# A change to a kernel

A Trainium2 kernel in raw Bass. Each change is traced through the code before it is run; then its result is given, and at the end why.

## The inputs

From the reference program:

~~~python
D_MODEL = 1024
BATCH = 1
SEQ = 128
DEPTH = 2
DEC_BATCH = 1
DEC_SEQ = 512
PAST_LEN = 256
GRID_W = 64
EPS = 1e-6
ROPE_THETA = 10000.0
BLOCK = 128
N_BRANCH = 3
A_HEADS = 8
A_NOPE = 64
A_ROPE = 32
A_QK = A_NOPE + A_ROPE
A_V = 64
Q_LORA = 384
KV_LORA = 256
B_GROUPS = 8
B_WIDTH = 512
B_CHUNK = 128
C_HEADS = 8
C_KV_HEADS = 2
C_GROUP = C_HEADS // C_KV_HEADS
C_HEAD_DIM = 64
WINDOW = 128
P_HEADS = 8
N_KEYS = 128
N_EXPERTS = N_KEYS * N_KEYS
P_QDIM = 256
P_TOPK = 16
TOKEN_BLOCK = 128
IN_SIZES = (Q_LORA, KV_LORA, A_ROPE, 2 * B_WIDTH, C_HEADS * C_HEAD_DIM,
            C_KV_HEADS * C_HEAD_DIM, C_KV_HEADS * C_HEAD_DIM, N_BRANCH * D_MODEL)
IN_DIM = sum(IN_SIZES)
IN_OFFSETS = tuple(sum(IN_SIZES[:i + 1]) for i in range(len(IN_SIZES) - 1))
kernel_name = 'hybrid_diffusion_prefix_trunk_step'
~~~

The reference program's inputs, by name, type and shape:

~~~text
x_prompt: float32 [1, 128, 1024]
x_sample: float32 [1, 512, 1024]
c: float32 [1, 1024]
cache_mla_ckv: float32 [1, 2, 256, 256]
cache_mla_krope: float32 [1, 2, 256, 32]
cache_swa_k: float32 [1, 2, 256, 2, 64]
cache_swa_v: float32 [1, 2, 256, 2, 64]
c_ctx: float32 [1024]
w_mod: float32 [2, 1024, 6144]
b_mod: float32 [2, 6144]
g_attn_norm: float32 [2, 1024]
w_in: float32 [2, 1024, 5536]
g_q_lora: float32 [2, 384]
w_uq: float32 [2, 384, 768]
g_kv_lora: float32 [2, 256]
w_ukv: float32 [2, 256, 1024]
g_qk_a_q: float32 [2, 96]
g_qk_a_k: float32 [2, 96]
w_o_a: float32 [2, 512, 1024]
g_v_b: float32 [2, 512]
w_s_b: float32 [2, 8, 128, 128]
b_s_b: float32 [2, 8, 128]
w_o_b: float32 [2, 512, 1024]
g_qk_c_q: float32 [2, 64]
g_qk_c_k: float32 [2, 64]
sink_c: float32 [2, 8]
w_o_c: float32 [2, 512, 1024]
w_out: float32 [2, 1024, 1024]
g_ffn_norm: float32 [2, 1024]
w_pq: float32 [2, 1024, 2048]
peer_keys: float32 [2, 8, 2, 128, 128]
peer_u: float32 [2, 16384, 1024]
peer_v: float32 [2, 16384, 1024]
~~~

## The kernel

This version passes the check below. Parts that the changes do not touch are left out, as marked.

~~~python
from contextlib import ExitStack
import concourse.bass as bass
from concourse import mybir
ALU = mybir.AluOpType
ACT = mybir.ActivationFunctionType
AX = mybir.AxisListType
F32 = mybir.dt.float32
U32 = mybir.dt.uint32
P = 128
D = 1024
L = 2
NT = 5
NKT = NT + 2
DK = D // P
EPS = 1e-6
H = 8
NOPE, ROPE, AQK = 64, 32, 96
QL, KVL = 384, 256
CD, CKV = 64, 2
TOPK = 16
NEXP = 128 * 128
SLOTS = H * TOPK
NEG = -1e30
LOW = -3.0e38
GAINS = {}
_at = 0
for _n, _s in (("kv", KVL), ("q", QL), ("qa", AQK), ("ka", AQK), ("v", 512), ("qc", CD), ("kc", CD), ("sink", H)):
    GAINS[_n] = (_at, _s)
    _at += _s
NG = _at
UNIT = 2048
NU = 5
UNITS = ([(("mod", b, k), 2048) for b in range(12) for k in range(2)]
         + [(("kv", 0, k), 4 * 288) for k in range(2)]
         + [(("cq", 0, k), 4 * 384) for k in range(2)]
         + [(("ukv", 0, 0), 2048)]
# ... lines 37 to 45 stand in the diff
UNO = {}
_at = 0
for _i, (_n, _s) in enumerate(UNITS):
# ... lines 49 to 69 stand in the diff
        if u < n:
# ... lines 71 to 79 left out
    s += [("oT", NT - 1, j) for j in range(2)]
    for bc in range(6):
        for i in range(NT):
# ... lines 83 to 94 stand in the diff
PAIR_NO = {s: j for j, s in enumerate(PAIRS)}
NB1, NB2 = 2, 3
LAST_USE = {}
for _n in UNO:
    LAST_USE[_n] = {"mod": lambda b: ("mod", b), "kv": lambda b: ("kv", 4), "cq": lambda b: ("cq", 4),
                    "ukv": lambda b: ("ukv", NKT - 1, 1), "u": lambda b: ("u", 4), "uq": lambda b: ("uq", 4, 1),
                    "v": lambda b: ("v", 4), "ws": lambda b: ("vm", 4), "qc": lambda b: ("qc", 4),
                    "kc": lambda b: ("kc", 4), "gate": lambda b: ("p", b, 4), "proj": lambda b: ("p", b, 4),
                    "out": lambda b: ("o", 4, 1), "pq": lambda b: ("pq", 2 * b + 1)}[_n[0]](_n[1])
# ... lines 104 to 110 stand in the diff
    NORM_AT[_k] = (_i, _at, _c, _w)
# ... lines 112 to 120 left out
RING = 8
GRP = 2
BODY = 32
TURNS = SLOTS // BODY
# ... lines 125 to 129 left out
        self.sem, self.layer = sem, layer
    def at(self, l, n):
        return l * self.layer + n
def build(nc, ins, outs):
    with ExitStack() as ctx:
        sb = lambda n, s, d=F32: ctx.enter_context(nc.sbuf_tensor(n, s, d))
        def signal(name, layer):
            return Signal(ctx.enter_context(nc.semaphore(name)), layer)
# ... lines 138 to 140 left out
        big = sb("big", [P, 7168 + 3584])
        arena = sb("arena", [P, NU * UNIT + NT * D + 6240])
        sq = sb("sq", [P, D])
# ... lines 144 to 148 left out
        gains = sb("gains", [P, NG])
        bs = sb("bs", [P, H])
        cond = sb("cond", [P, DK, 2])
# ... lines 152 to 158 left out
        hT = arena[:, NU * UNIT:NU * UNIT + NT * D].rearrange("p (k t) -> p k t", k=DK)
        S0 = NU * UNIT + NT * D
        scr = lambda a, n: arena[:, S0 + a:S0 + a + n]
        hbuf = [scr(0, D), scr(D, D)]
# ... lines 163 to 168 left out
        vb = [scr(512 * i, 512) for i in range(NT)]
        kcb = [scr(2560 + 128 * i, 128) for i in range(NT)]
# ... lines 171 to 175 left out
        mT = [scr(1024 + D * r, D) for r in range(2)]
        kaT = big[0:AQK, 0:7168].rearrange("p (h t) -> p h t", h=H)
        va = big[:, 7168:].rearrange("p (t n) -> p t n", t=NKT)
        merged = big[:, 0:NT * D].rearrange("p (t n) -> p t n", t=NT)
# ... lines 180 to 185 stand in the diff
        g2 = kcv[:, 0:2048].rearrange("p (s n) -> p s n", s=2)
        modrow = z[0:2, :, :].rearrange("p t n -> p (t n)")[:, 0:6144]
        zflat = z[:, :, :].rearrange("p t n -> p (t n)")
        h2 = zflat[:, 0:NT * D].rearrange("p (t n) -> p t n", t=NT)
        keys = zflat[:, 5120:7168].rearrange("p (q n) -> p q n", q=16)
        oT = [z[:, i, 0:1536].rearrange("p (k t) -> p k t", k=12) for i in range(NT)]
# ... lines 192 to 194 left out
        sc4 = scr(T0 + 512, 512)
# ... lines 196 to 207 left out
        gnext = scr(T0 + 2048, BODY)
# ... lines 209 to 219 left out
        modd = nc.dram_tensor("mod_rows", [2, 6144], F32, kind="Internal").ap()
        def uses(n, total, b):
            return (total - b + n - 1) // n
        x_in = signal("x_in", 0)
        const_in = signal("const_in", 0)
        cond_in = signal("cond_in", 0)
# ... lines 226 to 229 left out
        w_land = [signal(f"w_land{r}", 16 * uses(NU, len(UNITS), r)) for r in range(NU)]
        one_full = signal("one_full", len(ONES))
# ... lines 232 to 239 stand in the diff
        ss_ready = signal("ss_ready", len(NORMS))
        mid_ready = signal("mid_ready", len(NORMS))
        rstd_ready = signal("rstd_ready", len(NORMS))
        h_ready = signal("h_ready", 2 * NT)
        hT_ready = signal("hT_ready", 2 * NT)
# ... lines 245 to 254 left out
        qa_in = signal("qa_in", 2 * NT)
        qa_ready = signal("qa_ready", NT)
        v_in = signal("v_in", NT)
        v_ready = signal("v_ready", NT)
        ob_ready = signal("ob_ready", NT)
        qc_in = signal("qc_in", NT)
        qc_ready = signal("qc_ready", NT)
        kc_in = signal("kc_in", NT)
# ... lines 263 to 265 left out
        kv_stored = signal("kv_stored", 32)
# ... lines 267 to 273 left out
        sg_ready = signal("sg_ready", 6 * NT)
# ... lines 275 to 280 stand in the diff
        ce_ready = signal("ce_ready", NT * TURNS + 1)
        half_ready = signal("half_ready", 2 * NT * TURNS + 1)
        g_land = [signal(f"g_land{r}", 16 * NT * SLOTS // RING) for r in range(RING)]
# ... lines 284 to 287 left out
        slot_used = signal("slot_used", NT * SLOTS + RING)
# ... lines 289 to 292 left out
        def alone(eng):
            eng.sem_inc(waits_passed.sem, 1)
        def unit_ap(l, n):
            _, at, size = UNO[n]
            row = ins["weights"][bass.ds(l, 1), at:at + P * size]
            return row.rearrange("a (p n) -> (a p) n", p=P)
        def unit_in(name, k, shape):
            i, _, size = UNO[name]
# ... lines 301 to 303 left out
        def pair_of(step):
            return pair[PAIR_NO[step] % NB2]
# ... lines 306 to 314 stand in the diff
                        last = LAST_USE[UNITS[n - NU][0]]
                        if last in ONE_NO:
                            sp.wait_ge(one_full.sem, one_full.at(l, ONE_NO[last] + 1))
# ... lines 318 to 323 left out
                sp.wait_ge(layer_end.sem, layer_end.at(l, 5))
                alone(sp)
            for i in range(NT):
                dst = outs["y_prompt"][0] if i == 0 else outs["y_sample"][0, (i - 1) * P:i * P, :]
                sp.dma_start(dst, x[:, i, :]).then_inc(y_stored.sem, 16)
# ... lines 329 to 334 stand in the diff
            nc.gpsimd.memset(base[:], 0.0).then_inc(const_ready.sem, 1)
            pool.wait_ge(const_ready.sem, 1)
            alone(pool)
            with pool.Fori(0, L) as l:
                for e, (key, cols, width) in enumerate(NORMS):
                    _, at, _, _ = NORM_AT[key]
                    pool.wait_ge(ss_ready.sem, ss_ready.at(l, e + 1))
                    alone(pool)
                    nc.gpsimd.tensor_scalar(ss[:, at:at + cols], ss[:, at:at + cols], 1.0 / width, EPS,
                                            ALU.mult, ALU.add).then_inc(mid_ready.sem, 1)
                    pool.wait_ge(mid_ready.sem, mid_ready.at(l, e + 1))
# ... lines 346 to 353 stand in the diff
                            if s % HALF == 0:
                                pool.wait_ge(half_ready.sem, l * half_ready.layer + t * 2 + (2 * i * TURNS + s // HALF + 1))
                            pool.wait_ge(slot_used.sem, l * slot_used.layer + t * BODY + (i * SLOTS + s + 1))
# ... lines 357 to 365 left out
        def _(pe):
            MM = nc.tensor.matmul
# ... lines 368 to 371 left out
            with pe.Fori(0, L) as l:
                landed = set()
                def unit(name, k):
                    n = UNO[name][0]
                    if name not in landed:
                        landed.add(name)
                        pe.wait_ge(w_land[n % NU].sem, w_land[n % NU].at(l, 16 * (n // NU + 1)))
                    return unit_in(name, 0, k)
# ... lines 380 to 384 left out
                for step in STEPS:
                    kind, i = step[0], step[1]
                    if step in ONE_NO:
# ... lines 388 to 390 left out
                        dst = one_of(step)
                    elif step in PAIR_NO:
# ... lines 393 to 395 left out
                        dst = pair_of(step)
                    if kind == "mod":
                        for k in range(DK):
                            w = unit(("mod", i, k // 4), 4)
                            last = MM(dst[0:2, :], cond[:, k, :], w[:, k % 4, :], start=k == 0, stop=k == DK - 1)
# ... lines 401 to 406 stand in the diff
                            last = TR(dst[:, k * P:(k + 1) * P], src[:, k * P:(k + 1) * P], ident[:])
                        last.then_inc(pair_full.sem, 1)
                    elif kind in ("kv", "cq", "u", "v", "qc", "kc"):
                        if kind == "kv":
                            pe.wait_ge(hT_ready.sem, hT_ready.at(l, i + 1))
# ... lines 412 to 551 left out
                    elif kind == "pq":
# ... lines 553 to 564 stand in the diff
                    i, half = divmod(n, 2)
                    if n >= NB2:
                        pe.wait_ge(scores_ready.sem, scores_ready.at(l, n - NB2 + 1))
                    for q in range(8):
# ... lines 569 to 575 stand in the diff
                        pe.wait_ge(acc_used.sem, acc_used.at(l, i - 1))
# ... lines 577 to 591 left out
                pe.wait_ge(layer_end.sem, layer_end.at(l, 5))
# ... lines 593 to 602 stand in the diff
                row = lambda name: ins[name][bass.ds(l, 1)]
                act.dma_start(gains[:], row("gains").partition_broadcast(P).rearrange("p a n -> p (a n)")).then_inc(layer_in.sem, 16)
                act.dma_start(modrow, row("b_mod").partition_broadcast(2).rearrange("p a n -> p (a n)")).then_inc(layer_in.sem, 16)
                act.dma_start(bs[:], row("b_s").rearrange("a p n -> (a p) n")).then_inc(layer_in.sem, 16)
                act.dma_start(kcT[:, :, NT * P:], row("ctx_kT").rearrange("a p g t -> (a p) g t")).then_inc(layer_in.sem, 16)
# ... lines 608 to 614 stand in the diff
                        act.dma_start(rows[:, s, a, :], modd[s:s + 1, c * D:(c + 1) * D].partition_broadcast(P).rearrange("p a n -> p (a n)")).then_inc(rows_in.sem, 16)
                for step in STEPS:
                    kind, i = step[0], step[1]
                    if step in ONE_NO:
                        full, j, src = one_full, ONE_NO[step], one_of(step)
                        freed = one_free[j % NB1]
                    elif step in PAIR_NO:
                        full, j, src = pair_full, PAIR_NO[step], pair_of(step)
                        freed = pair_free[j % NB2]
                    if kind == "hT":
                        phase, i = step[1:]
                        act.wait_ge(full.sem, full.at(l, j + 1))
                        A(hT[:, :, i * P:(i + 1) * P], src.rearrange("p (k t) -> p k t", k=DK), ACT.Copy).then_inc(freed.sem, 1)
                        act.drain().then_inc(hT_ready.sem, 1)
                        if step == ("hT", 0, NT - 1):
# ... lines 630 to 635 stand in the diff
                        act.drain().then_inc(ready.sem, 1)
                        if step == ("cq", NT - 1):
# ... lines 638 to 643 stand in the diff
                        act.drain().then_inc(ckvT_ready.sem, 1)
                    elif kind == "ukv":
                        act.wait_ge(full.sem, full.at(l, j + 1))
                        if step[2] == 0:
                            if i >= 2:
                                act.wait_ge(pair_full.sem, pair_full.at(l, PAIR_NO[("kaT", i - 2)] + 1))
# ... lines 650 to 676 left out
                    elif kind == "kc":
# ... lines 678 to 680 left out
                        act.drain().then_inc(kc_in.sem, 1)
                    elif kind == "kcT":
                        act.wait_ge(full.sem, full.at(l, j + 1))
                        A(kcT[:, :, i * P:(i + 1) * P], src[0:CD, 0:256].rearrange("p (g t) -> p g t", g=CKV), ACT.Copy).then_inc(freed.sem, 1)
                        act.drain().then_inc(kcT_ready.sem, 1)
# ... lines 686 to 693 stand in the diff
                        A(qTb[i % 2][0:w, :], src[0:w, :], ACT.Copy).then_inc(freed.sem, 1)
# ... lines 695 to 700 stand in the diff
                        A(pb[i % 2][:, 0:n], src[:, 0:n], ACT.Exp, bias=negm[:, i:i + 1], accum_out=rsum[:, i:i + 1]).then_inc(freed.sem, 1)
                        act.drain().then_inc(exp_ready.sem, 1)
                    elif kind == "oT":
                        n = 8 if step[2] == 0 else 4
                        act.wait_ge(full.sem, full.at(l, j + 1))
# ... lines 706 to 711 stand in the diff
                    elif kind == "g":
                        n = i * NT + step[2]
                        act.wait_ge(full.sem, full.at(l, j + 1))
# ... lines 715 to 718 left out
                    elif kind == "mT":
                        act.wait_ge(full.sem, full.at(l, j + 1))
                        if i >= 2:
# ... lines 722 to 744 stand in the diff
                            n = i * SLOTS // GRP + g
                            if g < NGRP:
                                act.wait_ge(dots_ready.sem, l * dots_ready.layer + t * NGRP + (n + 1))
                                A(gel[:, g * GRP:(g + 1) * GRP], dots[:, g * GRP:(g + 1) * GRP], ACT.Gelu_apprx_tanh).then_inc(gel_ready.sem, 1)
# ... lines 749 to 759 left out
        def _(dve):
            V = nc.vector
            TT, TS, STT = V.tensor_tensor, V.tensor_scalar, V.scalar_tensor_tensor
# ... lines 763 to 769 stand in the diff
                def gain(name, heads):
                    a, n = GAINS[name]
                    return gains[:, a:a + n].unsqueeze(1).to_broadcast([P, heads, n])
                def stat(key):
                    e, at, cols, _ = NORM_AT[key]
                    return e, ss[:, at:at + cols], rstd[:, at:at + cols]
                def squares(key, src, width):
                    e, s, _ = stat(key)
                    V.tensor_tensor_reduce(out=sq[:, 0:width], in0=src, in1=src, scale=1.0, scalar=0.0,
                                           op0=ALU.mult, op1=ALU.add, accum_out=s).then_inc(ss_ready.sem, 1)
                def head_squares(key, src3, heads, n):
                    e, s, _ = stat(key)
                    t = sq[:, 0:heads * n].rearrange("p (h n) -> p h n", h=heads)
                    TT(t, src3, src3, ALU.mult)
                    dve.drain()
                    V.tensor_reduce(s, t, AX.X, ALU.add).then_inc(ss_ready.sem, 1)
                def wait_rstd(key):
                    e, _, r = stat(key)
                    dve.wait_ge(rstd_ready.sem, rstd_ready.at(l, e + 1))
                    return r
                def head_norm(key, src3, heads, n, gname):
                    r = wait_rstd(key)
                    TT(src3, src3, r.unsqueeze(2).to_broadcast([P, heads, n]), ALU.mult)
                    dve.drain()
                    TT(src3, src3, gain(gname, heads), ALU.mult)
                    dve.drain()
                def rotate(src3, heads, half, tile, at):
                    c = rope[:, tile - 1, at:at + half].unsqueeze(1).to_broadcast([P, heads, half])
                    s = rope[:, tile - 1, at + half:at + 2 * half].unsqueeze(1).to_broadcast([P, heads, half])
                    a, b = src3[:, :, 0:half], src3[:, :, half:2 * half]
                    t = sq[:, 0:2 * heads * half].rearrange("p (e h n) -> p e h n", e=2, h=heads)
                    TT(t[:, 0], a, s, ALU.mult)
                    TT(t[:, 1], b, s, ALU.mult)
                    dve.drain()
                    TT(a, a, c, ALU.mult)
                    TT(b, b, c, ALU.mult)
                    dve.drain()
# ... lines 807 to 833 stand in the diff
                    TS(gains[:, a:a + n], gains[:, a:a + n], float(d) ** -0.5, None, ALU.mult)
                for b in range(12):
                    j = ONE_NO[("mod", b)]
# ... lines 837 to 844 stand in the diff
                    dve.drain()
                a, n = GAINS["kv"]
# ... lines 847 to 857 left out
                for i in range(NKT):
                    k3 = kbuf[i % 2].rearrange("p (h n) -> p h n", h=H)
# ... lines 860 to 868 left out
                    head_squares(("ka", i), k3, H, AQK)
                    head_norm(("ka", i), k3, H, AQK, "ka")
# ... lines 871 to 895 stand in the diff
                    dve.wait_ge(one_full.sem, one_full.at(l, j + 1))
                    t = sq[:, 0:512].rearrange("p (g n) -> p g n", g=H)
                    TT(t, one_of(("vm", i)).rearrange("p (g n) -> p g n", g=H), bs[:].unsqueeze(2).to_broadcast([P, H, 64]), ALU.add).then_inc(one_free[j % NB1].sem, 1)
                    dve.drain()
# ... lines 900 to 926 stand in the diff
                        n = len(unit_keys(i)) * P + i % (2 * H) // H
                        dve.wait_ge(pair_full.sem, pair_full.at(l, PAIR_NO[step] + 1))
                        V.tensor_reduce(negm[:, i:i + 1], pair_of(step)[:, 0:n], AX.X, ALU.max, negate=True).then_inc(max_ready.sem, 1)
# ... lines 930 to 944 left out
                            dve.wait_ge(pair_full.sem, pair_full.at(l, PAIR_NO[("oT", t - 1, 1)] + 1))
                        TT(otok[:, 512 * m:512 * (m + 1)].rearrange("p (h n) -> p h n", h=H),
                           one[m].rearrange("p (h n) -> p h n", h=H), r.unsqueeze(2).to_broadcast([P, H, 64]), ALU.mult).then_inc(o_moved.sem, 1)
                    elif kind == "p":
# ... lines 949 to 958 left out
                        else:
                            TT(sq[:, 0:512], one_of(step), sg[n % 2], ALU.mult).then_inc(one_free[j % NB1].sem, 1)
                            dve.drain()
                            TT(m, m, sq[:, 0:512], ALU.add).then_inc(merge_done.sem, 1)
                            dve.drain()
                    elif kind == "o":
                        c = step[2]
# ... lines 966 to 978 stand in the diff
                    TS(iota[:, w:2 * w], iota[:, 0:w], float(w), None, ALU.add)
                    dve.drain()
                def top16(vals, inds, src, tmp):
# ... lines 982 to 986 left out
                    V.max(vals[:, 8:16], tmp)
# ... lines 988 to 994 stand in the diff
                        top16(v16[:, q * 16:(q + 1) * 16], i16[:, q * 16:(q + 1) * 16], sc4[:, q * P:(q + 1) * P], tmpk[q % 2][:, 0:P])
                    dve.drain()
# ... lines 997 to 1033 left out
                def refill(half):
                    a, b = half * HALF, (half + 1) * HALF
# ... lines 1036 to 1049 stand in the diff
                        refill(1)
                        for g in range(NGRP + 1):
# ... lines 1052 to 1088 left out
    def unit(l, name):
        kind, b, k = name
        blocks = lambda w: w.reshape(-1, P, w.shape[1]).transpose(1, 0, 2)
        w_in = a["w_in"][l]
        first = {"cq": (0, 384), "kv": (384, 672), "u": (672, 1184), "v": (1184, 1696), "qc": (1696, 2208), "kc": (2208, 2464)}
        if kind in first:
            lo, hi = first[kind]
            return blocks(w_in[512 * k:512 * (k + 1), lo:hi])
        if kind == "mod":
            return blocks(a["w_mod"][l][512 * k:512 * (k + 1), 512 * b:512 * (b + 1)])
        if kind == "gate":
            return blocks(w_in[512 * k:512 * (k + 1), 2464 + 512 * b:2464 + 512 * (b + 1)])
        if kind == "proj":
            w = a[("w_o_a", "w_o_b", "w_o_c")[b // 2]][l]
            return blocks(w[:, 512 * (b % 2):512 * (b % 2 + 1)])
        if kind == "out":
            return blocks(a["w_out"][l][512 * k:512 * (k + 1), 512 * b:512 * (b + 1)])
        if kind == "ukv":
            w = a["w_ukv"][l].reshape(KVL, H, 2, 64).transpose(0, 2, 1, 3).reshape(KVL, D)
            return blocks(w)
        if kind == "uq":
            return blocks(a["w_uq"][l][:, 384 * k:384 * (k + 1)])
        if kind == "ws":
            return a["w_s_b"][l].transpose(2, 0, 1)
        if kind == "pq":
            w = a["w_pq"][l][:, 256 * b:256 * (b + 1)].reshape(DK, P, 2, P)
            return w.transpose(1, 2, 0, 3)
# ... lines 1116 to 1118 left out
        for name, (_, at, size) in UNO.items():
# ... lines 1120 to 1131 left out
    cond = np.concatenate([a["c_ctx"][None], a["c"]], axis=0)
# ... lines 1133 to 1140 left out
    row, col = (pos // 64).astype(np.float32), (pos % 64).astype(np.float32)
# ... lines 1142 to 1153 left out
def kernel(**inputs):
# ... lines 1155 to 1158 left out
    ins = {n: nc.dram_tensor(f"in_{n}", v.shape, mybir.dt.from_np(v.dtype), kind="ExternalInput").ap() for n, v in arrays.items()}
    outs = {n: nc.dram_tensor(f"out_{n}", s, F32, kind="ExternalOutput").ap() for n, s in _OUTS.items()}
# ... lines 1161 to 1163 left out
~~~

## The check

Each version is built for the chip and then run in the instruction-level simulator with its race detector on. The run must end, and the outputs must be finite and agree with the reference within bounds. A version can fail by a data race, a semaphore race, a deadlock, NaN or inf, wrong values, a read of memory that it has not written, or a refusal by the build. The simulator fills memory that was never written with NaN and refuses most reads of bytes that still belong to an earlier tile. The race detector takes semaphore waits and drains, with what follows from them, as order. Queue order serves between TensorE's matmuls and transposes, except in the row-tile case below; on another engine it does not order a compute instruction's write after an earlier compute instruction's read, whatever the distance. It also counts as data races, when nothing orders them, two engines on one PSUM bank and 32-partition quadrant, reads included; two matmuls from different row tiles of one tiling mode into one bank and quadrant; and two Pool instructions in which different Q7 cores both read or both write the same 16 partitions, the cores being counted from each operand's start partition. A wait on an engine's compute instruction covers its earlier compute instructions. Most reads of SBUF or PSUM bytes last written under another tensor's name are refused, padding included.

## Change 1, to the kernel above

~~~diff
--- before.py
+++ after.py
@@ -37,9 +37,9 @@
          + [(("u", 0, k), 2048) for k in range(2)]
          + [(("uq", 0, k), 3 * 384) for k in range(2)]
          + [(("v", 0, k), 2048) for k in range(2)]
+         + [(("kc", 0, k), 1024) for k in range(2)]
          + [(("ws", 0, 0), 1024)]
          + [(("qc", 0, k), 2048) for k in range(2)]
-         + [(("kc", 0, k), 1024) for k in range(2)]
          + [((n, 2 * b + c, k), 2048) for b in range(3) for c in range(2) for n, k in (("gate", 0), ("gate", 1), ("proj", 0))]
          + [(("out", c, k), 2048) for c in range(2) for k in range(2)]
          + [(("pq", q, 0), 2048) for q in range(8)])
@@ -49,21 +49,24 @@
     UNO[_n] = (_i, _at, _s)
     _at += P * _s
 WTOTAL = _at
+HEAD = 12 - NT
 def tensor_steps():
-    s = [("mod", b) for b in range(12)]
-    s += [("hT", 0, i) for i in range(NT)]
+    s = []
+    for b in range(12):
+        s += [("mod", b)]
+        s += [("hT", 0, b - HEAD)] if b >= HEAD else []
     s += [("kv", i) for i in range(NT)] + [("cq", i) for i in range(NT)]
     for i in range(NKT):
         s += [("ckvT", i)] if i < NT else []
         s += [("ukv", i, 0), ("ukv", i, 1)]
         s += [("kaT", i - 1)] if i else []
+        s += [("u", i)] if i < NT else [("cqT", i - NT), ("uq", i - NT, 0), ("uq", i - NT, 1)]
     s += [("kaT", NKT - 1)]
-    s += [("u", i) for i in range(NT)]
-    for i in range(NT):
+    for i in range(NKT - NT, NT):
         s += [("cqT", i), ("uq", i, 0), ("uq", i, 1)]
-    s += [("v", i) for i in range(NT)]
+    s += [("v", i) for i in range(NT)] + [("kc", i) for i in range(NT)]
     s += [("vm", i) for i in range(NT)]
-    s += [("qc", i) for i in range(NT)] + [("kc", i) for i in range(NT)] + [("kcT", i) for i in range(NT)]
+    s += [("qc", i) for i in range(NT)] + [("kcT", i) for i in range(NT)]
     n = 2 * H * NT
     s += [("qT", 0)]
     for u in range(n + 2):
@@ -83,12 +86,15 @@
             s += [("g", bc, i), ("p", bc, i)]
     for i in range(NT):
         s += [("mT", i), ("o", i, 0), ("o", i, 1)]
-    s += [("hT", 1, i) for i in range(NT)]
-    s += [("pq", q) for q in range(16)]
+        s += [("hT", 1, i - 1)] if i else []
+    s += [("hT", 1, NT - 1)]
+    for q in range(16):
+        s += [("pq", q)]
+        s += [("sc", 0)] if q == 4 else []
     return s
 STEPS = tensor_steps()
 ONE = ("mod", "kv", "cq", "ukv", "u", "uq", "v", "vm", "qc", "kc", "g", "p", "o")
-TWO = ("hT", "ckvT", "kaT", "cqT", "kcT", "qT", "s", "PT", "oT", "mT", "pq")
+TWO = ("hT", "ckvT", "kaT", "cqT", "kcT", "qT", "s", "PT", "oT", "mT", "pq", "sc")
 ONES = [s for s in STEPS if s[0] in ONE]
 PAIRS = [s for s in STEPS if s[0] in TWO]
 ONE_NO = {s: j for j, s in enumerate(ONES)}
@@ -104,7 +110,8 @@
 NORMS = ([(("n", 0), NT, D)] + [(("ckv", i), 1, KVL) for i in range(NT)] + [(("cq", i), 1, QL) for i in range(NT)]
          + [(("ka", i), H, AQK) for i in range(NKT)] + [(("qa", i), H, AQK) for i in range(NT)]
          + [(("v", i), 1, 512) for i in range(NT)]
-         + [(("qc", i), H, CD) for i in range(NT)] + [(("kc", i), CKV, CD) for i in range(NT)] + [(("n", 1), NT, D)])
+         + [(("kc", i), CKV, CD) for i in range(NT)] + [(("qc", i), H, CD) for i in range(NT)]
+         + [(("n", 1, i), 1, D) for i in range(NT)])
 NORM_AT = {}
 _at = 0
 for _i, (_k, _c, _w) in enumerate(NORMS):
@@ -180,6 +187,9 @@
         g1 = big[:, 5120:7168].rearrange("p (s n) -> p s n", s=2)
         rows = big[:, 0:4096].rearrange("p (s a n) -> p s a n", s=2, a=2)
         grow = big[:, 4096:5120]
+        scale2 = big[:, 7168:9216].rearrange("p (s n) -> p s n", s=2)
+        grow2 = big[:, 9216:10240]
+        shift2 = scr(3072, 2 * D).rearrange("p (s n) -> p s n", s=2)
         pqT = big[:, 0:16 * NT * P].rearrange("p (t q n) -> p t q n", t=NT, q=16)
         kcT = kcv[0:CD, 0:1792].rearrange("p (g t) -> p g t", g=CKV)
         vc = kcv[:, 1792:2688].rearrange("p (t n) -> p t n", t=NKT)
@@ -232,8 +242,8 @@
         one_free = [signal(f"one_free{b}", uses(NB1, len(ONES), b)) for b in range(NB1)]
         pair_full = signal("pair_full", len(PAIRS))
         pair_free = [signal(f"pair_free{b}", uses(NB2, len(PAIRS), b)) for b in range(NB2)]
-        mod_stored = signal("mod_stored", 16)
-        mod_ready = signal("mod_ready", 1)
+        mod_stored = signal("mod_stored", 32)
+        mod_ready = signal("mod_ready", 2)
         rows_in = signal("rows_in", 2 * 16 * 5)
         gates_in = signal("gates_in", 16 * 4)
         keys_in = signal("keys_in", 16)
@@ -275,6 +285,7 @@
         merge_done = signal("merge_done", 6 * NT)
         mT_ready = signal("mT_ready", NT)
         pq_ready = signal("pq_ready", 16)
+        first_scores = signal("first_scores", 1)
         scores_full = signal("scores_full", 2 * NT)
         scores_ready = signal("scores_ready", 2 * NT)
         cv_ready = signal("cv_ready", NT * TURNS + 1)
@@ -306,9 +317,6 @@
         block = ctx.enter_context(nc.Block())
         @block.sync
         def _(sp):
-            for i in range(NT):
-                src = ins["x_prompt"][0] if i == 0 else ins["x_sample"][0, (i - 1) * P:i * P, :]
-                sp.dma_start(x[:, i, :], src).then_inc(x_in.sem, 16)
             with sp.Fori(0, L) as l:
                 for n, (name, size) in enumerate(UNITS):
                     if n >= NU:
@@ -329,6 +337,9 @@
             sp.wait_ge(y_stored.sem, 16 * NT)
         @block.gpsimd
         def _(pool):
+            for i in range(NT):
+                src = ins["x_prompt"][0] if i == 0 else ins["x_sample"][0, (i - 1) * P:i * P, :]
+                pool.dma_start(x[:, i, :], src).then_inc(x_in.sem, 16)
             nc.gpsimd.memset(zeros[:], 0.0)
             nc.gpsimd.memset(mhalf[:], -0.5)
             nc.gpsimd.memset(ones[:], 1.0)
@@ -346,8 +357,6 @@
                     alone(pool)
                     nc.gpsimd.tensor_tensor(rstd[:, at:at + cols], ss[:, at:at + cols],
                                             mhalf[:].to_broadcast([P, cols]), ALU.pow).then_inc(rstd_ready.sem, 1)
-                pool.wait_ge(pair_full.sem, pair_full.at(l, len(PAIRS)))
-                alone(pool)
                 for i in range(NT):
                     with pool.Fori(0, TURNS) as t:
                         for s in range(BODY):
@@ -401,6 +410,13 @@
                         last.then_inc(one_full.sem, 1)
                     elif kind == "hT":
                         phase, i = step[1:]
+                        if (phase, i) == (1, NT - 1):
+                            j = PAIR_NO[("pq", 0)]
+                            pe.wait_ge(pair_free[j % NB2].sem, pair_free[j % NB2].at(l, j // NB2))
+                            pe.wait_ge(hT_ready.sem, hT_ready.at(l, 2 * NT - 1))
+                            w = unit(("pq", 0, 0), 16)
+                            for k in range(DK):
+                                MM(pair_of(("pq", 0))[:, 0:512], w[:, k, :], hT[:, k, 0:512], start=k == 0, stop=k == DK - 1)
                         pe.wait_ge(h_ready.sem, h_ready.at(l, phase * NT + i + 1))
                         src = h2[:, i, :] if phase else hbuf[i % 2]
                         for k in range(DK):
@@ -553,12 +569,20 @@
                         if i == 0:
                             pe.wait_ge(hT_ready.sem, hT_ready.at(l, 2 * NT))
                         w = unit(("pq", i // 2, 0), 16)
-                        for a, b in ((0, 512), (512, NT * P)):
+                        for a, b in ((0, 512), (512, NT * P))[i == 0:]:
                             for k in range(DK):
                                 last = MM(dst[:, a:b], w[:, i % 2 * 8 + k, :], hT[:, k, a:b], start=k == 0, stop=k == DK - 1)
                         last.then_inc(pair_full.sem, 1)
+                        if i % 2 and i // 2 >= 8 - NU:
+                            r = i // 2 - (8 - NU)
+                            pe.drain().then_inc(slot_used.sem, 1 if r < NU - 1 else RING - (NU - 1))
+                    elif kind == "sc":
+                        pe.wait_ge(pq_ready.sem, pq_ready.at(l, 4))
+                        pe.wait_ge(keys_in.sem, keys_in.at(l, 16))
+                        for q in range(4):
+                            last = MM(dst[:, q * P:(q + 1) * P], pqT[:, 0, q, :], keys[:, q, :], start=True, stop=True)
+                        last.then_inc(pair_full.sem, 1)
                 pe.wait_ge(pq_ready.sem, pq_ready.at(l, 16))
-                pe.wait_ge(keys_in.sem, keys_in.at(l, 16))
                 for b in range(NB2):
                     pe.wait_ge(pair_free[b].sem, pair_free[b].at(l, pair_free[b].layer))
                 for n in range(2 * NT):
@@ -569,7 +593,6 @@
                         last = MM(pair[n % NB2][:, q * P:(q + 1) * P], pqT[:, i, 8 * half + q, :], keys[:, 8 * half + q, :], start=True, stop=True)
                     last.then_inc(scores_full.sem, 1)
                 pe.wait_ge(scores_ready.sem, scores_ready.at(l, 2 * NT))
-                pe.drain().then_inc(slot_used.sem, RING)
                 for i in range(NT):
                     a = acc[i % 2]
                     if i >= 2:
@@ -593,10 +616,10 @@
         @block.scalar
         def _(act):
             A = nc.scalar.activation
+            act.dma_start(cond[:], ins["cond"]).then_inc(cond_in.sem, 16)
             act.dma_start(ident[:], ins["ident"]).then_inc(const_in.sem, 16)
             act.dma_start(mask[:], ins["mask"]).then_inc(const_in.sem, 16)
             act.dma_start(rope[:], ins["rope"]).then_inc(const_in.sem, 16)
-            act.dma_start(cond[:], ins["cond"]).then_inc(cond_in.sem, 16)
             act.wait_ge(cond_in.sem, 16)
             A(sq[:, 0:2 * DK], cond[:].rearrange("p k s -> p (k s)"), ACT.Sigmoid).then_inc(cond_ready.sem, 1)
             with act.Fori(0, L) as l:
@@ -608,7 +631,7 @@
                 act.dma_start(vc[:, NT:, :], row("ctx_v").rearrange("a p t n -> (a p) t n")).then_inc(layer_in.sem, 16)
                 act.dma_start(grow, row("g_norm")[:, 0:D].partition_broadcast(P).rearrange("p a n -> p (a n)")).then_inc(rows_in.sem, 16)
                 act.wait_ge(mod_ready.sem, mod_ready.at(l, 1))
-                act.dma_start(modd, modrow).then_inc(mod_stored.sem, 16)
+                act.dma_start(modd[:, 0:2 * D], modrow[:, 0:2 * D]).then_inc(mod_stored.sem, 16)
                 act.wait_ge(mod_stored.sem, mod_stored.at(l, 16))
                 for s in range(2):
                     for a, c in ((0, 1), (1, 0)):
@@ -630,6 +653,9 @@
                             act.dma_start(ckvT_ctx, row("ctx_ckvT").rearrange("a p k t -> (a p) k t")).then_inc(layer_in.sem, 16)
                             act.dma_start(kr_ctx, row("ctx_kr").rearrange("a p n -> (a p) n")).then_inc(layer_in.sem, 16)
                     elif kind in ("kv", "cq", "qc"):
+                        if step == ("kv", 0):
+                            act.wait_ge(mod_ready.sem, mod_ready.at(l, 2))
+                            act.dma_start(modd[:, 2 * D:], modrow[:, 2 * D:]).then_inc(mod_stored.sem, 16)
                         dst, ready = {"kv": (z0[i], z0_ready), "cq": (zq[i], zq_ready), "qc": (z[:, i, 512:1024], qc_in)}[kind]
                         act.wait_ge(full.sem, full.at(l, j + 1))
                         A(dst, src[:, 0:dst.shape[1]], ACT.Copy).then_inc(freed.sem, 1)
@@ -638,6 +664,7 @@
                             act.wait_ge(ckv_ready.sem, ckv_ready.at(l, 1))
                             act.dma_start(outs["new_mla_ckv"][0, bass.ds(l, 1)].rearrange("a p n -> (a p) n"), z0[0][:, 0:KVL]).then_inc(latents_stored.sem, 16)
                             act.dma_start(outs["new_mla_krope"][0, bass.ds(l, 1)].rearrange("a p n -> (a p) n"), z0[0][:, KVL:288]).then_inc(latents_stored.sem, 16)
+                            act.wait_ge(mod_stored.sem, mod_stored.at(l, 32))
                     elif kind == "ckvT":
                         act.wait_ge(full.sem, full.at(l, j + 1))
                         A(latT[i % 2][:, 0:256], src[:, 0:256], ACT.Copy).then_inc(freed.sem, 1)
@@ -686,8 +713,6 @@
                         if i == 0:
                             act.dma_start(outs["new_swa_k"][0, bass.ds(l, 1)].rearrange("a p g n -> (a p) (g n)"), kcb[0]).then_inc(kv_stored.sem, 16)
                             act.dma_start(outs["new_swa_v"][0, bass.ds(l, 1)].rearrange("a p g n -> (a p) (g n)"), vc[:, 0, :]).then_inc(kv_stored.sem, 16)
-                        if i == NT - 1:
-                            act.wait_ge(kv_stored.sem, kv_stored.at(l, 32))
                     elif kind == "qT":
                         w = AQK if i % 2 == 0 else CD
                         act.wait_ge(full.sem, full.at(l, j + 1))
@@ -695,6 +720,8 @@
                         act.drain().then_inc(qT_ready.sem, 1)
                     elif kind == "s":
                         n = len(unit_keys(i)) * P + i % (2 * H) // H
+                        if i == 0:
+                            act.wait_ge(kv_stored.sem, kv_stored.at(l, 32))
                         act.wait_ge(max_ready.sem, max_ready.at(l, i + 1))
                         if i >= 2:
                             act.wait_ge(pair_full.sem, pair_full.at(l, PAIR_NO[("PT", i - 2)] + 1))
@@ -706,6 +733,10 @@
                         A(oT[i][:, 8 * step[2]:8 * step[2] + n, :], src[:, 0:n * P].rearrange("p (k t) -> p k t", k=n), ACT.Copy).then_inc(freed.sem, 1)
                         act.drain().then_inc(oT_ready.sem, 1)
                         if step == ("oT", NT - 1, 1):
+                            act.dma_start(grow2, row("g_norm")[:, D:2 * D].partition_broadcast(P).rearrange("p a n -> p (a n)")).then_inc(rows_in.sem, 16)
+                            for s in range(2):
+                                for dst, c in ((scale2, 4), (shift2, 3)):
+                                    act.dma_start(dst[:, s, :], modd[s:s + 1, c * D:(c + 1) * D].partition_broadcast(P).rearrange("p a n -> p (a n)")).then_inc(rows_in.sem, 16)
                             for s in range(2):
                                 for dst, c in ((g1, 2), (g2, 5)):
                                     act.dma_start(dst[:, s, :], modd[s:s + 1, c * D:(c + 1) * D].partition_broadcast(P).rearrange("p a n -> p (a n)")).then_inc(gates_in.sem, 16)
@@ -722,23 +753,24 @@
                             act.wait_ge(one_full.sem, one_full.at(l, ONE_NO[("o", i - 2, 1)] + 1))
                         A(mT[i % 2], src, ACT.Copy).then_inc(freed.sem, 1)
                         act.drain().then_inc(mT_ready.sem, 1)
-                        if i == NT - 1:
-                            act.dma_start(grow, row("g_norm")[:, D:2 * D].partition_broadcast(P).rearrange("p a n -> p (a n)")).then_inc(rows_in.sem, 16)
-                            for s in range(2):
-                                for a, c in ((0, 4), (1, 3)):
-                                    act.dma_start(rows[:, s, a, :], modd[s:s + 1, c * D:(c + 1) * D].partition_broadcast(P).rearrange("p a n -> p (a n)")).then_inc(rows_in.sem, 16)
+                        if i == 0:
                             act.dma_start(keys, row("keysT").rearrange("a p q n -> (a p) q n")).then_inc(keys_in.sem, 16)
                     elif kind == "pq":
                         act.wait_ge(full.sem, full.at(l, j + 1))
                         A(pqT[:, :, i, :], src[:, 0:NT * P].rearrange("p (t n) -> p t n", t=NT), ACT.Copy).then_inc(freed.sem, 1)
                         act.drain().then_inc(pq_ready.sem, 1)
+                        if i == 8:
+                            act.wait_ge(cv_ready.sem, cv_ready.at(l, 1))
+                            A(gnext, gnext, ACT.Exp).then_inc(ce_ready.sem, 1)
+                    elif kind == "sc":
+                        act.wait_ge(full.sem, full.at(l, j + 1))
+                        A(sc4, src[:, 0:512], ACT.Copy).then_inc(freed.sem, 1)
+                        act.drain().then_inc(first_scores.sem, 1)
                 for n in range(2 * NT):
                     i, half = divmod(n, 2)
                     act.wait_ge(scores_full.sem, scores_full.at(l, n + 1))
                     A(pqT[:, i, 8 * half:8 * half + 8, :], pair[n % NB2].rearrange("p (q k) -> p q k", q=8), ACT.Copy)
                     act.drain().then_inc(scores_ready.sem, 1)
-                act.wait_ge(cv_ready.sem, cv_ready.at(l, 1))
-                A(gnext, gnext, ACT.Exp).then_inc(ce_ready.sem, 1)
                 for i in range(NT):
                     with act.Fori(0, TURNS) as t:
                         for g in range(NGRP + 1):
@@ -763,7 +795,6 @@
             dve.wait_ge(cond_ready.sem, 1)
             cflat = cond[:].rearrange("p k s -> p (k s)")
             TT(cflat, cflat, sq[:, 0:2 * DK], ALU.mult).then_inc(cond_ready.sem, 1)
-            dve.wait_ge(x_in.sem, 16 * NT)
             dve.wait_ge(const_in.sem, 16 * 3)
             dve.wait_ge(const_ready.sem, 1)
             with dve.Fori(0, L) as l:
@@ -807,27 +838,14 @@
                     TT(a, a, t[:, 1], ALU.subtract)
                     TT(b, b, t[:, 0], ALU.add)
                     dve.drain()
-                def model_norm(phase):
-                    _, s, _ = stat(("n", phase))
-                    for i in range(NT):
-                        last = V.tensor_tensor_reduce(out=sq[:], in0=x[:, i, :], in1=x[:, i, :], scale=1.0, scalar=0.0,
-                                                      op0=ALU.mult, op1=ALU.add, accum_out=s[:, i:i + 1])
-                        if i < NT - 1:
-                            dve.drain()
-                    last.then_inc(ss_ready.sem, 1)
-                    dve.wait_ge(rows_in.sem, rows_in.at(l, 80 * (phase + 1)))
-                    for st in range(2):
-                        STT(rows[:, st, 0, :], rows[:, st, 0, :], 1.0, grow, ALU.add, ALU.mult)
-                    dve.drain()
-                    r = wait_rstd(("n", phase))
-                    for i in range(NT):
-                        st = min(i, 1)
-                        if phase == 0 and i >= 2:
-                            dve.wait_ge(pair_full.sem, pair_full.at(l, PAIR_NO[("hT", 0, i - 2)] + 1))
-                        dst = h2[:, i, :] if phase else hbuf[i % 2]
-                        STT(dst, x[:, i, :], r[:, i:i + 1], rows[:, st, 0, :], ALU.mult, ALU.mult)
-                        dve.drain()
-                        TT(dst, dst, rows[:, st, 1, :], ALU.add).then_inc(h_ready.sem, 1)
+                def row_squares(i, dst):
+                    return V.tensor_tensor_reduce(out=sq[:], in0=x[:, i, :], in1=x[:, i, :], scale=1.0, scalar=0.0,
+                                                  op0=ALU.mult, op1=ALU.add, accum_out=dst)
+                def modulate(dst, i, r, scale, shift):
+                    st = min(i, 1)
+                    STT(dst, x[:, i, :], r, scale[:, st, :], ALU.mult, ALU.mult)
+                    dve.drain()
+                    TT(dst, dst, shift[:, st, :], ALU.add).then_inc(h_ready.sem, 1)
                 dve.wait_ge(layer_in.sem, layer_in.at(l, 80))
                 for name, d in (("qa", AQK), ("qc", CD)):
                     a, n = GAINS[name]
@@ -837,8 +855,30 @@
                     dve.wait_ge(one_full.sem, one_full.at(l, j + 1))
                     last = TT(modrow[:, b * 512:(b + 1) * 512], one_of(("mod", b))[0:2, :], modrow[:, b * 512:(b + 1) * 512], ALU.add)
                     last.then_inc(one_free[j % NB1].sem, 1)
+                    if b == 1:
+                        dve.wait_ge(x_in.sem, 16 * NT)
+                    if b in (1, 2):
+                        _, s, _ = stat(("n", 0))
+                        for i in ((0, 1), (2, 3, 4))[b - 1]:
+                            last = row_squares(i, s[:, i:i + 1])
+                            if i < NT - 1:
+                                dve.drain()
+                        if b == 2:
+                            last.then_inc(ss_ready.sem, 1)
+                    elif b == 3:
+                        dve.drain().then_inc(mod_ready.sem, 1)
+                    elif b == HEAD - 2:
+                        dve.wait_ge(rows_in.sem, rows_in.at(l, 80))
+                        for st in range(2):
+                            STT(rows[:, st, 0, :], rows[:, st, 0, :], 1.0, grow, ALU.add, ALU.mult)
+                        dve.drain()
+                    elif HEAD - 1 <= b < HEAD - 1 + NT:
+                        i = b - (HEAD - 1)
+                        r = wait_rstd(("n", 0))
+                        if i >= 2:
+                            dve.wait_ge(pair_full.sem, pair_full.at(l, PAIR_NO[("hT", 0, i - 2)] + 1))
+                        modulate(hbuf[i % 2], i, r[:, i:i + 1], rows[:, :, 0, :], rows[:, :, 1, :])
                 dve.drain().then_inc(mod_ready.sem, 1)
-                model_norm(0)
                 for i in range(NT):
                     dve.wait_ge(z0_ready.sem, z0_ready.at(l, i + 1))
                     squares(("ckv", i), z0[i][:, 0:KVL], KVL)
@@ -871,25 +911,31 @@
                     if 1 <= i < NT:
                         rotate(k3[:, :, NOPE:], H, ROPE // 2, i, 0)
                     dve.drain().then_inc(ka_ready.sem, 1)
+                for i in range(NT + 1):
+                    if i < NT:
+                        dve.wait_ge(qa_in.sem, qa_in.at(l, 2 * i + 2))
+                        head_squares(("qa", i), z[:, i, 1024:1792].rearrange("p (h n) -> p h n", h=H), H, AQK)
+                        dve.drain()
+                    if i:
+                        q3 = z[:, i - 1, 1024:1792].rearrange("p (h n) -> p h n", h=H)
+                        head_norm(("qa", i - 1), q3, H, AQK, "qa")
+                        if i > 1:
+                            rotate(q3[:, :, NOPE:], H, ROPE // 2, i - 1, 0)
+                        dve.drain().then_inc(qa_ready.sem, 1)
+                a, n = GAINS["v"]
+                for i in range(NT + 1):
+                    if i < NT:
+                        dve.wait_ge(v_in.sem, v_in.at(l, i + 1))
+                        squares(("v", i), vb[i], 512)
+                        dve.drain()
+                    if i:
+                        r = wait_rstd(("v", i - 1))
+                        STT(vb[i - 1], vb[i - 1], r, gains[:, a:a + n], ALU.mult, ALU.mult).then_inc(v_ready.sem, 1)
                 for i in range(NT):
-                    q3 = z[:, i, 1024:1792].rearrange("p (h n) -> p h n", h=H)
-                    dve.wait_ge(qa_in.sem, qa_in.at(l, 2 * i + 2))
-                    head_squares(("qa", i), q3, H, AQK)
-                    dve.drain()
-                for i in range(NT):
-                    dve.wait_ge(v_in.sem, v_in.at(l, i + 1))
-                    squares(("v", i), vb[i], 512)
-                    dve.drain()
-                for i in range(NT):
-                    r = wait_rstd(("v", i))
-                    a, n = GAINS["v"]
-                    STT(vb[i], vb[i], r, gains[:, a:a + n], ALU.mult, ALU.mult).then_inc(v_ready.sem, 1)
-                for i in range(NT):
-                    q3 = z[:, i, 1024:1792].rearrange("p (h n) -> p h n", h=H)
-                    head_norm(("qa", i), q3, H, AQK, "qa")
-                    if i:
-                        rotate(q3[:, :, NOPE:], H, ROPE // 2, i, 0)
-                    dve.drain().then_inc(qa_ready.sem, 1)
+                    k3 = kcb[i].rearrange("p (h n) -> p h n", h=CKV)
+                    dve.wait_ge(kc_in.sem, kc_in.at(l, i + 1))
+                    head_squares(("kc", i), k3, CKV, CD)
+                    dve.drain()
                 for i in range(NT):
                     j = ONE_NO[("vm", i)]
                     dve.wait_ge(u_in.sem, u_in.at(l, i + 1))
@@ -900,27 +946,22 @@
                     TT(z[:, i, 0:512], z[:, i, 0:512], sq[:, 0:512], ALU.mult).then_inc(ob_ready.sem, 1)
                     dve.drain()
                 for i in range(NT):
-                    q3 = z[:, i, 512:1024].rearrange("p (h n) -> p h n", h=H)
-                    dve.wait_ge(qc_in.sem, qc_in.at(l, i + 1))
-                    head_squares(("qc", i), q3, H, CD)
-                    dve.drain()
-                for i in range(NT):
-                    k3 = kcb[i].rearrange("p (h n) -> p h n", h=CKV)
-                    dve.wait_ge(kc_in.sem, kc_in.at(l, i + 1))
-                    head_squares(("kc", i), k3, CKV, CD)
-                    dve.drain()
-                for i in range(NT):
                     k3 = kcb[i].rearrange("p (h n) -> p h n", h=CKV)
                     head_norm(("kc", i), k3, CKV, CD, "kc")
                     if i:
                         rotate(k3, CKV, CD // 2, i, 32)
                     dve.drain().then_inc(kc_ready.sem, 1)
-                for i in range(NT):
-                    q3 = z[:, i, 512:1024].rearrange("p (h n) -> p h n", h=H)
-                    head_norm(("qc", i), q3, H, CD, "qc")
+                for i in range(NT + 1):
+                    if i < NT:
+                        dve.wait_ge(qc_in.sem, qc_in.at(l, i + 1))
+                        head_squares(("qc", i), z[:, i, 512:1024].rearrange("p (h n) -> p h n", h=H), H, CD)
+                        dve.drain()
                     if i:
-                        rotate(q3, H, CD // 2, i, 32)
-                    dve.drain().then_inc(qc_ready.sem, 1)
+                        q3 = z[:, i - 1, 512:1024].rearrange("p (h n) -> p h n", h=H)
+                        head_norm(("qc", i - 1), q3, H, CD, "qc")
+                        if i > 1:
+                            rotate(q3, H, CD // 2, i - 1, 32)
+                        dve.drain().then_inc(qc_ready.sem, 1)
                 for step in STEPS:
                     kind, i = step[0], step[1]
                     if kind == "s":
@@ -966,13 +1007,25 @@
                         j = ONE_NO[step]
                         if i == 0 and c == 0:
                             dve.wait_ge(gates_in.sem, gates_in.at(l, 64))
+                            dve.wait_ge(rows_in.sem, rows_in.at(l, 160))
+                            for st in range(2):
+                                STT(scale2[:, st, :], scale2[:, st, :], 1.0, grow2, ALU.add, ALU.mult)
+                            dve.drain()
                         dve.wait_ge(one_full.sem, one_full.at(l, j + 1))
                         TT(sq[:, 0:512], one_of(step), g1[:, min(i, 1), c * 512:(c + 1) * 512], ALU.mult).then_inc(one_free[j % NB1].sem, 1)
                         dve.drain()
                         xs = x[:, i, c * 512:(c + 1) * 512]
                         TT(xs, xs, sq[:, 0:512], ALU.add)
                         dve.drain()
-                model_norm(1)
+                        if c == 1:
+                            row_squares(i, stat(("n", 1, i))[1]).then_inc(ss_ready.sem, 1)
+                            dve.drain()
+                        if c == 0 and i:
+                            modulate(h2[:, i - 1, :], i - 1, wait_rstd(("n", 1, i - 1)), scale2, shift2)
+                            dve.drain()
+                        if step == ("o", NT - 1, 1):
+                            modulate(h2[:, i, :], i, wait_rstd(("n", 1, i)), scale2, shift2)
+                            dve.drain()
                 V.memset(iota, 0.0)
                 dve.drain()
                 for w in (1, 2, 4, 8):
@@ -988,7 +1041,7 @@
                     dve.drain()
                     V.max_index(inds[:, 8:16], vals[:, 8:16], tmp)
                 def choose_keys(turn, part):
-                    if part == 0:
+                    if part == 0 and turn is not None:
                         V.tensor_copy(sc4, big[:, bass.ds(turn * 512, 512)])
                         dve.drain()
                     for q in range(2 * part, 2 * part + 2):
@@ -1036,14 +1089,17 @@
                     V.tensor_copy(ihead[:, a:b], inext[:, a:b])
                     V.tensor_copy(ghead[:, a:b], gnext[:, a:b])
                     dve.drain().then_inc(half_ready.sem, 1)
-                dve.wait_ge(scores_ready.sem, scores_ready.at(l, 2 * NT))
-                choose_keys(0, 0)
-                choose_keys(0, 1)
+                dve.wait_ge(first_scores.sem, first_scores.at(l, 1))
+                alone(dve)
+                choose_keys(None, 0)
+                choose_keys(None, 1)
                 choose_pairs()
                 choose_rows(0)
                 choose_rows(1)
                 choose_gates(ce_ready.at(l, 1))
                 refill(0)
+                dve.wait_ge(scores_ready.sem, scores_ready.at(l, 2 * NT))
+                alone(dve)
                 for i in range(NT):
                     with dve.Fori(0, TURNS) as t:
                         dve.drain()
~~~

### Trace

1. Hunks in order.
- UNITS: kc goes ahead of ws.
- STEPS: hT(0) inside mod, u/cqT/uq inside the ukv loop, kc before vm, hT(1) among o, a new pair step `("sc", 0)`.
- NORMS: kc before qc, and phase 1 becomes five one-column norms.
- `scale2`, `grow2` in `big`; `shift2` at scr 3072..5120.
- `mod_stored` 32, `mod_ready` 2, new `first_scores`.
- The x loads go from SP to Pool; Pool loses its `pair_full` wait.
- PE: pq 0's first half is issued in hT(1,4); `slot_used` is raised in pieces; sc matmuls.
- ACT: cond first, modd stored in halves, `kv_stored` wait moved, rows and keys DMAs earlier, gnext Exp at pq 8.
- DVE: norms folded into the mod and o loops, reordered qa, v, kc, vm, qc, early key choice.

2. Weights. Units 0..23 are mod, 24-25 kv, 26-27 cq, 28 ukv, 29-30 u, 31-32 uq, 33-34 v, 35-36 kc, 37 ws, 38-39 qc. Does the interleaved loop need more than five units live? It needs 28..32, in slots 3,4,0,1,2: exactly five. Units 31 and 32 wait for cq 4; 33 waits for ukv(6,1); 36 for uq(4,1); 38 for v 4. Each last use comes earlier in STEPS than the new unit's first use, so no cycle.

3. The mod loop, HEAD = 7. DVE makes tile i at b = 6+i; PE transposes it after mod 7+i. For i = 2, DVE at b = 8 waits for hT(0,0), which PE issues after mod 7, already freed by DVE. At b = 10, i = 4 waits for hT(0,2), issued after mod 9. No cycle, and hbuf[i%2] is reused only after its transpose.

4. Is sq safe at b = 1 in layer 0? `TT(cflat, cflat, sq[:, 0:2 * DK]...)` reads it, and the old final drain no longer stands between. That TT raises `cond_ready`; by the printed signals PE's mod matmuls consume cond, and DVE has waited on `one_full` for mod 0. PE's own cond wait is among the omitted lines, but it is unchanged. The chain puts the read before the write. `x_in` is waited for at b = 1 before the first row square.

5. modrow. Chunks 0..3 are columns 0..2047; at b = 3 a drain raises `mod_ready` to 1, and ACT stores exactly 0:2D. DVE's later writes are at 2048 and up. The second store follows `mod_ready` 2, and ACT waits for 32 at cq 4, before any u copy into z. The places of z0 and zq are in left-out lines; the printed explicit z targets (u, qc, qa columns) all come after that wait. `rows_in` reaches 80 before b = 5 and its second 80 are issued only after oT(4,1), so no threshold is met by the wrong increments.

6. Norm order. Pool walks n0, ckv, cq, ka, qa, v, kc, qc, n1. DVE's printed loops raise `ss_ready` in that order for qa 0..4, v 0..4, kc 0..4, qc 0..4, then one per o tile. In each pipelined loop the squares of i precede the norm of i-1, with a drain before rotate reuses sq. DVE's kc squares wait for `kc_in`, and PE's kc precedes vm, whose banks DVE frees: no cycle.

7. cqT inside the ukv loop. cqT(0) comes at i = 5, after ukv(5); the latT readers up to ukv(4) are earlier on PE, and the Trainium skill states that matmuls complete in program order. Context tiles 5 and 6 have their own `ckvT_ctx`.

8. scale2, grow2, shift2. Their DMAs follow `full` of oT(4,1), so PE's reads of va are over. merged takes big 0..5119, g1 5120..7167, scale2 7168..9215, grow2 9216..10239: disjoint, within 10752. mT ends at scr 3072, where shift2 starts. pqT later overwrites them, but pq 0's copy needs pq 0's matmul, hence `hT_ready` 2*NT, hence the last modulate. DVE waits for `rows_in` 160 before use.

9. The o loop. After `xs` a drain precedes row_squares; modulate(i-1) runs at o(i,0), and PE asks for hT(1,i-1) only after o(i,1). h2 takes z 0..5119, keys 5120..7167; oT's readers, the p steps, are done by mT(0).

10. Early pq 0. The pairs before it are mT(4), hT(1,3), hT(1,4); with three buffers its own bank was mT(4)'s, and `pair_free...at(l, j // NB2)` covers it. `hT_ready` 2*NT-1 = 9 gives tiles 0..3, columns 0..511. hT(1,4) goes to another pair buffer. At i = 0 the slice `[True:]` leaves only (512, 640), the second bank, with its own start. No partial sum is cleared. ACT's write to columns 512..639 is disjoint.

11. sc. PE waits for `pq_ready` 4 and keys, so q = 0..3 are written; the four matmuls each stand alone in 128 columns of one bank. ACT copies to sc4, drains, raises `first_scores`. ACT at pq 8 blocks on `cv_ready`; DVE raises it from sc alone, then needs `ce_ready`, which ACT gives. No cycle. pqT is overwritten by scores only after sc's read.

12. `slot_used`. Can Pool gather over a live weight? Units total 70; pq 3..7 are units 65..69, slots 0..4. After pq steps 7, 9, 11, 13 the count is 1, 2, 3, 4; after 15 it is 8, freeing slot 4 and the tail over hT. The gather of s waits for s+1, so slot r follows its last reader and PE drained. Could a consumer's increment meet s = 4's wait first? DVE starts its gather loop only after `scores_ready` 2*NT, beyond pq 15. So no.

13. `kv_stored` now comes at s 0, after qT 0 may be written. The place of qTb is left out, so an overlap with kcb (scr 2560..3199) cannot be shown; the store only reads kcb and vc.

14. Counts, orders and banks agree everywhere printed. The riskiest new access is the gather into weight slots during pq, closed by `pe.drain().then_inc(slot_used.sem, 1 if r < NU - 1 else RING - (NU - 1))`. The residual risk is a data race through omitted aliases. The forecast is a pass.

Verdict before the run: it passes the check (chance of passing: 75 in 100).

### Result

The version passed the check.

## Why change 1 passed

A near version failed with a data race:

~~~text
RaceCondition: Single-core race (core 0)
WRITE(sq) without proper synchronization with prior op WRITE(sq) which is DVE instruction #520, but this WRITE is only synchronized with DVE instructions through #519.
Prior Instruction I-12067 : DVE TENSOR_TENSOR_REDUCE out=[dt.float32@sq_set:[[1024, 128], [1, 1024]], dt.float32@ss_set+166:[[171, 128], [1, 1]]] in=[dt.float32@x_set:[[5120, 128], [1, 1024]], dt.float32@x_set:[[5120, 128], [1, 1024]], 0, 1] isa_opcode=174 verify=True op_name=TENSOR_TENSOR_REDUCE rd1_en=True subdim=0 shape=CustomDveShape.TTSS imm2=0.0 row=1 perf_max=0 stateful=False 
[cut]
~~~

From that version to this one:

~~~diff
--- before.py
+++ after.py
@@ -1020,4 +1020,5 @@
                         if c == 1:
                             row_squares(i, stat(("n", 1, i))[1]).then_inc(ss_ready.sem, 1)
+                            dve.drain()
                         if c == 0 and i:
                             modulate(h2[:, i - 1, :], i - 1, wait_rstd(("n", 1, i - 1)), scale2, shift2)
~~~

The place most easily broken is `sq` in the `o` loop. At `c == 1`, `row_squares(i, stat(("n", 1, i))[1])` writes all 1024 columns of `sq`. The next step, `("o", i + 1, 0)`, writes `sq[:, 0:512]`. Its only wait, `one_full`, depends on PE's matmuls and says nothing of the reduction. The `ss_ready` increment returns through Pool to `wait_rstd`, but for tile i that stands after this write. Only `dve.drain()` after `row_squares` closes the gap.

The near version lacks that line. Its message names the earlier write: `TENSOR_TENSOR_REDUCE` into `sq_set` and `ss_set+166`. The norms ahead of phase 1 take 5+5+5+56+40+5+10+40 = 166 columns, so this is tile 0 of phase 1. The later write is cut off; likely it is `TT(sq[:, 0:512], one_of(step), ...)` of `("o", 1, 0)`. DVE #520 was the reduction, and order reached only #519.

The deciding rule comes from the message: a second write on DVE to the same bytes needs a wait or drain after the first. In the kernel before the change, `model_norm` drained between its reductions. The Trainium skill, in "VectorE: DVE Perf Modes", warns of same-engine reads after writes without a semaphore; for two writes it does not say.

The trace in hindsight. The forecast was right. Step 9 came nearest to the deciding place but quoted only half: "After `xs` a drain precedes row_squares". It did not follow `sq` from the reduction to the next tile's product, where the added `dve.drain()` decides, and step 14 named the gather as the riskiest access instead. No step's conclusion is false, but two details are wrong: step 1's "halves" of modd are 2048 and 4096 of 6144 columns, and in step 8 pqT, in big 0..10239, overwrites scale2 and grow2 but not shift2, which lies in scr. Recounted and right: 70 units, pq 3..7 in slots 0..4, `slot_used` reaching 8, `hT_ready` 9 for tiles 0..3. Step 4 leaned on PE's omitted wait for cond, step 5 on the places of z0 and zq, step 11 on the omitted gate choice, step 12 on the omitted gather buffers, step 13 on qTb. The pass settles those doubts for the simulator; chip behaviour is not run.

To carry over. When a reduction with a full-size scratch output is moved into a loop whose next trip writes the same scratch, check that a drain or wait stands between the two writes; a semaphore raised by the reduction helps only if its return is waited for before the second write.
